# A change to a kernel

A Trainium2 kernel in raw Bass. Each change is traced through the code before it is run; then its result is given, and at the end why.

## The inputs

From the reference program:

~~~python
D_MODEL = 1024
BATCH = 1
SEQ = 256
DEPTH = 2
DEC_BATCH = 1
DEC_SEQ = 64
PAST_LEN = 512
CHUNK = 64
QBLOCK = 128
HEAD_DIM = 64
GROUP_WIDTH = D_MODEL // 4
N_GH = GROUP_WIDTH // HEAD_DIM
RMS_EPS = 1e-6
ROPE_THETA = 10000.0
LRU_WIDTH = GROUP_WIDTH
LRU_BLOCKS = N_GH
LRU_BLOCK = LRU_WIDTH // LRU_BLOCKS
CONV_W = 4
LRU_C = 8.0
MLA_HEADS = N_GH
MLA_Q_RANK = GROUP_WIDTH
MLA_KV_RANK = GROUP_WIDTH // 2
MLA_NOPE = HEAD_DIM
MLA_ROPE = HEAD_DIM // 2
MLA_V = HEAD_DIM
RET_HEADS = N_GH
RET_DK = HEAD_DIM
RET_DV = HEAD_DIM
MLSTM_HEADS = N_GH
MLSTM_DK = HEAD_DIM
MLSTM_DV = HEAD_DIM
FFN_HIDDEN = -(-8 * D_MODEL // (3 * 256)) * 256
IN_SIZES = (LRU_WIDTH, LRU_WIDTH,
            MLA_Q_RANK, MLA_KV_RANK, MLA_ROPE,
            RET_HEADS * RET_DK, RET_HEADS * RET_DK, RET_HEADS * RET_DV, RET_HEADS * RET_DV,
            MLSTM_HEADS * MLSTM_DK, MLSTM_HEADS * MLSTM_DK, MLSTM_HEADS * MLSTM_DV, MLSTM_HEADS * MLSTM_DV,
            2 * MLSTM_HEADS)
~~~

The reference program's inputs, by name, type and shape:

~~~text
x_prompt: float32 [1, 256, 1024]
x_sample: float32 [1, 64, 1024]
cache_mla_ckv: float32 [2, 1, 512, 128]
cache_mla_krope: float32 [2, 1, 512, 32]
state_lru_h: float32 [2, 1, 256]
state_lru_conv: float32 [2, 1, 3, 256]
state_ret: float32 [2, 1, 4, 64, 64]
state_mlstm_C: float32 [2, 1, 4, 64, 64]
state_mlstm_n: float32 [2, 1, 4, 64]
state_mlstm_m: float32 [2, 1, 4]
norm_mix: float32 [2, 1024]
w_in: float32 [2, 1024, 2984]
lru_conv_w: float32 [2, 4, 256]
lru_conv_b: float32 [2, 256]
lru_wa: float32 [2, 4, 64, 64]
lru_ba: float32 [2, 256]
lru_wx: float32 [2, 4, 64, 64]
lru_bx: float32 [2, 256]
lru_lambda: float32 [2, 256]
mla_q_norm: float32 [2, 256]
mla_wq_b: float32 [2, 256, 384]
mla_qn_norm: float32 [2, 64]
mla_qr_norm: float32 [2, 32]
mla_kv_norm: float32 [2, 128]
mla_kr_norm: float32 [2, 32]
mla_wkv_b: float32 [2, 128, 512]
mla_kn_norm: float32 [2, 64]
mlstm_b_if: float32 [2, 8]
out_norm: float32 [2, 1024]
w_out: float32 [2, 1024, 1024]
norm_ffn: float32 [2, 1024]
w_gu: float32 [2, 1024, 5632]
w_down: float32 [2, 2816, 1024]
~~~

## The kernel

This version passes the check below. Parts that the changes do not touch are left out, as marked.

~~~python
from contextlib import ExitStack
import numpy as np
import concourse.bass as bass
from concourse import mybir
ALU = mybir.AluOpType
ACT = mybir.ActivationFunctionType
AX = mybir.AxisListType
F32 = mybir.dt.float32
P = 128
D = 1024
KT = D // P
SEQ, DEC, PAST = 256, 64, 512
DEPTH = 2
T = SEQ + DEC
TP = 384
NT = TP // P
G = 256
H, HD = 4, 64
# ... lines 19 to 25 left out
AW = SEQ + DEC + CONV - 1
# ... lines 27 to 53 left out
def constants():
    parts, at, n = [], {}, 0
# ... lines 56 to 59 left out
        at[name] = (n, a.shape[1])
# ... lines 61 to 66 left out
    pos = np.concatenate([np.arange(SEQ), PAST + np.arange(DEC), np.zeros(TP - T)]).astype(np.float32)
# ... lines 68 to 81 left out
    put("cross", np.concatenate([np.exp((np.arange(DEC)[None, :] + 1.0) * lg[row_head(p)][:, None])
# ... lines 83 to 157 left out
CHUNK_AT = {c[0]: i for i, c in enumerate(CHUNKS)}
# ... lines 159 to 164 left out
def build(nc, I, O):
    with ExitStack() as ctx:
# ... lines 167 to 169 left out
        def sem(name):
            if name not in sems:
                sems[name] = ctx.enter_context(nc.semaphore(name))
            return sems[name]
# ... lines 174 to 181 left out
        hT = sb("hT", [P, KT, TP])
# ... lines 183 to 229 left out
        qlT = view(bstart, 2 * TP).rearrange("p (k n) -> p k n", k=2)
        qls = view(bstart + 2 * TP, 2 * TP).rearrange("p (k n) -> p k n", k=2)
# ... lines 232 to 234 left out
        qT = view(bstart + 896, TP)
# ... lines 236 to 262 left out
        qh = part(H, T)
        kf = part(2, TP)
# ... lines 265 to 267 left out
        vaug = part(NT, H, HD + 1)
# ... lines 269 to 273 left out
        wt = part(2, 576)
        vw = part(2, NT, HD + 1)
        qg = part(H, P)
        ytm_at = wk
        ytm = part(NT, H, HD)
        ybm = part(NT, H, HD)
# ... lines 280 to 304 left out
        pastT = ybm[:, :, :, :].rearrange("p t h e -> p (t h e)")[:, 256:768]
# ... lines 306 to 312 left out
        mift = sb("mift", [P, NT, 64])
        bro = raw[0:H, 3, :]
        mro = sb("mro", [H, T])
        r1 = sb("r1", [H, TP])
        r2 = sb("r2", [H, T])
        r3 = sb("r3", [H, DEC + H])
        nm = sb("nm", [H, TP])
        ctm = sb("ctm", [P, NT, H])
        em = sb("em", [P, NT, H])
        glb = sb("glb", [P, H + 2 * DEC])
# ... lines 323 to 330 left out
        seen = [0] * 8
# ... lines 332 to 334 left out
        before = {}
# ... lines 336 to 345 left out
        def claim(pe, use, l):
            for prev in before[use]:
                if prev is not None:
# ... lines 349 to 363 left out
        def need(eng, name, l, n, k=None):
            assert per.setdefault(name, n) == n, name
            eng.wait_ge(sem(name), l * n + (n if k is None else k))
        def stepper(eng, chain):
            def step(ins, name=None, bank_read=None):
                if bank_read is not None:
                    use, l = bank_read
                    k = banks[use][0]
                    ins.then_inc(read[k], 1)
                    eng.wait_ge(read[k], l * nfill[k] + order[use])
                    return
                k = name or chain
                made[k] = made.get(k, 0) + 1
                ins.then_inc(sem(k), 1)
                eng.wait_ge(sem(k), made[k])
# ... lines 379 to 396 left out
        def row(name, n, src, at=0):
# ... lines 398 to 437 left out
        def _(sp):
            for e in range(2):
                half = slice(e * D // 2, (e + 1) * D // 2)
                sp.dma_start(xtm[:, 1, half], I["x_prompt"][0, P:2 * P, half]).then_inc(sem(f"x_loaded{e}"), 16)
                sp.dma_start(xtm[0:DEC, 2, half], I["x_sample"][0, :, half]).then_inc(sem(f"x_loaded{e}"), 16)
# ... lines 443 to 450 left out
            for l in range(DEPTH):
# ... lines 452 to 455 left out
                for i, (name, which, c0, n) in enumerate(CHUNKS):
# ... lines 457 to 488 left out
            for n, (a, e) in enumerate(((0, 512), (512, 768), (896, 1024), (768, 896))):
# ... lines 490 to 492 left out
                if n < 2:
                    sp.wait_ge(sem("y_out_s"), n + 1)
                    sp.dma_start(O["ys"][0, :, a:e], yout[0:DEC, 2, a:e]).then_inc(sem("y_written"), 16)
# ... lines 496 to 504 left out
        MIX_CHUNKS = [f"f{j}" for j in range(1, FT)] + [f"y{q}_{r}" for q in range(NQ) for r in range(3)]
        def quarters(name, l):
            g = l * NCH + CHUNK_AT[name]
            n = 3 if name.endswith("_2") else 4
            return ring[:, g % SLOTS, 0:n * 512].rearrange("p (k j g n) -> p k j g n", j=2, g=2, n=P), n
        @block.gpsimd
        def _(pool):
            step = stepper(pool, "pool_chain")
            def pair_halves(l):
                need(pool, "normed", l, KT)
                wait_filled(pool, "ql1", l)
                h_at = lambda j, t: hT[:, j::2, t * HT:(t + 1) * HT]
                made_at = sem("pair_halves")
                tt = nc.gpsimd.tensor_tensor
                tt(hp[:, 0], h_at(0, 1), h_at(0, 0), ALU.subtract).then_inc(made_at, 1)
                tt(hp[:, 1], h_at(1, 1), h_at(0, 1), ALU.subtract).then_inc(made_at, 1)
                pool.wait_ge(made_at, 4 * l + 1)
                tt(hp[:, 2], h_at(1, 1), hp[:, 0], ALU.subtract).then_inc(made_at, 1)
                pool.wait_ge(made_at, 4 * l + 3)
                tt(hp[:, 3], h_at(1, 0), hp[:, 2], ALU.subtract).then_inc(made_at, 1)
                pool.wait_ge(made_at, 4 * l + 4)
            def pair_weights(l, i):
                name = PAIRS[i]
                w, _ = quarters(name, l)
                s2, s3, s4 = sums_of(name)
                if i == 0 and l == 0:
                    pool.wait_ge(sem("pair_halves"), 4)
                elif i == 1:
                    wait_filled(pool, "kvr", l)
                    if l == 0:
                        pool.wait_ge(sem("rows_turned"), 3)
                elif name in ("mq", "mk"):
                    wait_used(pool, PAIRS[i - 2], l)
                elif name == "rv":
                    need(pool, "dmx", l, H, 2)
                elif name == "rg":
                    need(pool, "y_d", l, 1)
                    wait_filled(pool, f"do{H - 1}", l)
                    wait_used(pool, "rv", l)
                    step(nc.gpsimd.tensor_tensor(hp4, hT[:, 1::2, 0:HT], hp[:, 2], ALU.subtract))
                wait_chunk(pool, name, l)
                a11, a12, a21, a22 = w[:, :, 0, 0, :], w[:, :, 1, 0, :], w[:, :, 0, 1, :], w[:, :, 1, 1, :]
                tt = nc.gpsimd.tensor_tensor
                step(tt(s3, a11, a21, ALU.subtract))
                step(tt(a21, a21, a22, ALU.add))
                step(tt(s2, a21, a11, ALU.subtract))
                step(tt(s4, a12, s2, ALU.subtract), "mixed")
            def mix_weights(l, i):
                name = MIX_CHUNKS[i]
                w, n = quarters(name, l)
                s2, s3, s4 = (sums[:, i % MSLOTS, s, 0:n, :] for s in range(3))
                if i < MSLOTS:
                    wait_filled(pool, "co3", l)
                else:
                    wait_used(pool, MIX_CHUNKS[i - MSLOTS], l)
                if i == 1:
                    need(pool, "h_sums", l, 4)
                wait_chunk(pool, name, l)
                a11, a12, a21, a22 = w[:, :, 0, 0, :], w[:, :, 1, 0, :], w[:, :, 0, 1, :], w[:, :, 1, 1, :]
                tt = nc.gpsimd.tensor_tensor
                step(tt(s3, a11, a21, ALU.subtract))
                step(tt(a21, a21, a22, ALU.add))
                step(tt(s2, a21, a11, ALU.subtract))
# ... lines 568 to 573 stand in the diff
                pool.dma_start(dst, src, allow_slow_non_contiguous=True).then_inc(sem("out_done"), 16)
            def out_wait(mark):
                pool.wait_ge(sem("out_done"), 16 * mark)
            def load_latents(l):
                pool.dma_start(pckv[:, :, :], I["cache_mla_ckv"][l, 0].rearrange("(a p) c -> p a c", p=P)).then_inc(
                    sem("latents_loaded"), 16)
                pool.dma_start(wqb[:, :, :], I["mla_wq_b"][l].rearrange("(k p) n -> p k n", p=P)).then_inc(
                    sem("latents_loaded"), 16)
# ... lines 582 to 588 stand in the diff
                    wait_chunk(pool, "ql", 0)
                    load_latents(0)
                    pool.wait_ge(sem("cleared_small"), 5)
                    for cdst, csrc in CIN:
                        pool.dma_start(cdst, csrc, allow_slow_non_contiguous=True).then_inc(sem("cin_loaded"), 16)
                    c1 = cat["negmask"][0]
                    pool.dma_start(cst[:, 2 * P:c1], I["consts"][:, 2 * P:c1]).then_inc(sem("consts_loaded"), 16)
                    for cdst, csrc in SMALL[0:4]:
                        pool.dma_start(cdst, csrc, allow_slow_non_contiguous=True).then_inc(sem("consts_loaded"), 16)
                    for cdst, csrc in SMALL[5::2]:
                        pool.dma_start(cdst, csrc, allow_slow_non_contiguous=True).then_inc(sem("tables_loaded"), 16)
                    pool.dma_start(cst[:, c1:], I["consts"][:, c1:]).then_inc(sem("tables_loaded"), 16)
                pair_weights(l, 0)
                if l > 0:
                    pair_halves(l)
                for i in range(1, 4):
                    pair_weights(l, i)
                need(pool, "ckv_new", l, 1)
                out(O["p_ckv"][l, 0].rearrange("(t p) c -> p t c", p=P), ckvn[:, 0:2, :])
                out(O["s_ckv"][l, 0], ckvn[0:DEC, 2, :])
                need(pool, "m_rows", l, 1)
                pool.wait_ge(sem("tables_loaded"), NTABLES + 32 * l)
                for h in range(H):
                    arrived = sem("tables_loaded") if h < 2 else sem("latents_loaded")
                    pool.dma_start(r2b[h], r2[h:h + 1, :].unsqueeze(1).broadcast_to([1, P, T])).then_inc(arrived, 16)
                need(pool, "krope_new", l, 1)
                out(O["p_krope"][l, 0].rearrange("(t p) c -> p t c", p=P), krr[:, 0:2, :])
                out(O["s_krope"][l, 0], krr[0:DEC, 2, :])
                out(O["p_mm"][l].rearrange("b h -> h b"), mro[:, SEQ - 1:SEQ])
                out(O["s_mm"][l].rearrange("b h -> h b"), mro[:, T - 1:T])
                need(pool, "q_ready", l, 1)
                both, first = slice(QD, QD + 2), slice(QD, QD + 1)
                for x, n, masked, val in ((kT, KTILES * P, 64, NEG), (qT, TP, 0, 1.0)):
                    step(nc.gpsimd.memset(x[both, 0:n], 0.0))
                    step(nc.gpsimd.memset(x[both, P + masked:P + masked + 64], val))
                    step(nc.gpsimd.memset(x[first, P + masked:P + masked + 64], 0.0))
                    step(nc.gpsimd.memset(x[first, masked:masked + 64], val))
                pool.wait_ge(sem("out_done"), 16 * nout[0])
                now_made(pool, "b_out")
                def rotate(n):
                    p = n % 2
                    t2 = dmx[:, 0:T]
                    need(pool, "raw_c", l, 4, n + 1)
                    for q in range(4):
                        to, of = slice(32 * q, 32 * q + 32), slice(32 * (q ^ 1), 32 * (q ^ 1) + 32)
                        step(nc.gpsimd.tensor_copy(t2[to], raws[n][of]))
                    step(nc.gpsimd.tensor_tensor(t2, t2, C("sin_f"), ALU.mult))
                    step(nc.gpsimd.tensor_tensor(raws[n], raws[n], C("cos_f"), ALU.mult))
                    if n < 2:
                        for a in range(2):
                            rs = slice(a * HD, (a + 1) * HD)
                            step(nc.gpsimd.tensor_tensor(qh[rs, 2 * p + a, :], raws[n][rs], t2[rs], ALU.add),
                                 "rq_ready" if a else None)
                    else:
                        step(nc.gpsimd.tensor_tensor(kf[:, p, 0:T], raws[n], t2, ALU.add), "rk_ready")
                for grp in "dc":
                    if grp == "c":
                        if l == 0:
                            pool.wait_ge(sem("tables_loaded"), NTABLES)
                        pair_weights(l, PAIRS.index("rg"))
                        need(pool, "decay_d", l, H)
                        wait_filled(pool, f"ds{H - 1}", l)
                        for n in range(4):
                            rotate(n)
                    for h in range(H):
                        if grp == "d" and h == 0:
                            pair_weights(l, PAIRS.index("rv"))
                        need(pool, f"state_{grp}", l, H, h + 1)
                        for s, pre in ((0, "p"), (1, "s")):
                            if grp == "d":
                                out(O[pre + "_mC"][l, 0, h], sst[0:HD, h % 2, s, :])
                                out(O[pre + "_mn"][l, :, h, :], sst[HD:HD + 1, h % 2, s, :])
                            else:
                                out(O[pre + "_ret"][l, 0, h], sst[0:HD, h % 2, s, :])
                        pool.wait_ge(sem("out_done"), 16 * nout[0])
                        now_made(pool, "state_out")
                need(pool, "lru_x_in", l, 1)
                for s, (pre, e) in enumerate((("p", SEQ), ("s", 323))):
                    for k in range(2):
                        out(O[pre + "_lru_conv"][l, 0, :, k * P:(k + 1) * P].rearrange("j p -> p j"),
                            xpad[:, k, e:e + 3])
                need(pool, "lru_scanned", l, 1)
                for s, (pre, e) in enumerate((("p", SEQ - 1), ("s", AW - 1))):
                    for k in range(2):
                        out(O[pre + "_lru_h"][l, :, k * P:(k + 1) * P].rearrange("b p -> p b"),
                            ah[:, k, e:e + 1])
                pool.wait_ge(sem("out_done"), 16 * nout[0])
                now_made(pool, "a_out")
                if l + 1 < DEPTH:
                    wait_filled(pool, "kv2", l)
                    load_latents(l + 1)
                for i in range(MIXES):
                    mix_weights(l, i)
                if l + 1 < DEPTH:
                    wait_filled(pool, f"yc{NQ - 1}", l)
                    for t, val in ((qh[HD:P, 0::2, :], 0.0), (qh[0:HD, 1::2, :], 0.0), (kf[:, :, T:TP], 0.0),
                                   (wt[:, :, T:576], 0.0), (qg[:, :, DEC:P], 0.0), (vaug[:, :, :, HD:HD + 1], 1.0)):
                        step(nc.gpsimd.memset(t, val), "recleared")
            pool.wait_ge(sem("out_done"), 16 * nout[0])
        @block.tensor
        def _(pe):
            mm = nc.tensor.matmul
            def fill(ins, use):
                ins.then_inc(filled[banks[use][0]], 1)
            pe.wait_ge(sem("set_up"), 1)
            for _ in range(WARM):
                mm(ps[:, 7, 0:P], dmx[:, 0:P], dmx[:, 0:P], start=True, stop=True)
            pe.wait_ge(sem("x_cleared"), 1)
            def turn_x(ks):
                pe.wait_ge(sem(f"x_loaded{ks[0] // (KT // 2)}"), 64 if ks[0] == 0 else 48)
                for k in ks:
                    for t in range(NT):
                        ins = nc.tensor.transpose(ps[:, k, t * P:(t + 1) * P], xtm[:, t, k * P:(k + 1) * P], ident)
                    ins.then_inc(sem("pre_filled"), 1)
            turn_x(range(0, KT // 2))
# ... lines 704 to 715 stand in the diff
                ins = mm(bank("ms1", 0, T), C("ones"), hT[:, k, 0:T], start=(k == 0), stop=(k == KT - 1))
            fill(ins, "ms1")
            def norm_sum(use, l):
                claim(pe, use, l)
                for n, k in enumerate((0, KT - 2, KT - 1)):
                    if k >= KT - 2:
                        need(pe, "squared", l, 2 * KT, k + 1)
                    else:
                        pe.wait_ge(sem("sq_six"), l)
                    ins = mm(bank(use, 0, T), C("ones"), hT[:, k, 0:T], start=(n == 0), stop=(k == KT - 1))
                fill(ins, use)
            def feature(use, l, name, c, m, right=hT, ks=range(KT)):
                if ks[0] == 0:
                    claim(pe, use, l)
                    wait_chunk(pe, name, l)
                w = chunk(name, l, 256)
                for k in ks:
                    if right is not hT:
                        if l == 0 and k < KT // 2:
                            pe.wait_ge(sem("cols_ready"), k + 2)
                        else:
                            pe.wait_ge(sem("mix_gained"), l * KT // 2 + k + 1 - (0 if l else KT // 2))
                    ins = mm(bank(use, 0, T, m), w[:, k, c:c + m], right[:, k, 0:T], start=(k == 0), stop=(k == KT - 1))
                if ks[-1] == KT - 1:
                    fill(ins, use)
            def pair_product(name, l, p, opens=False, closes=False):
                w, _ = quarters(name, l)
                s2, s3, s4 = sums_of(name)
                x, at = {1: ("a", 0), 2: ("a", 2), 6: ("a", 1), 5: ("b", 0), 7: ("b", 1), 3: ("c", 0), 4: ("c", 1)}[p]
                use = name + x
                if opens:
                    claim(pe, use, l)
                if p in (3, 5, 6, 7):
                    need(pe, "mixed", l, MADE, PAIRS.index(name) + 1)
                for k in range(KT // 2):
                    left = {1: w[:, k, 0, 0, :], 2: w[:, k, 1, 0, :], 3: s4[:, k, :], 4: w[:, k, 1, 1, :],
                            5: w[:, k, 0, 1, :], 6: s2[:, k, :], 7: s3[:, k, :]}[p]
                    right = {1: hT[:, 2 * k, 0:HT], 2: hT[:, 2 * k + 1, 0:HT], 3: hT[:, 2 * k + 1, HT:T],
                             4: hp[:, 3, k, :] if name != "rg" else hp4[:, k, :],
                             5: hp[:, 0, k, :], 6: hp[:, 2, k, :], 7: hp[:, 1, k, :]}[p]
                    ins = mm(bank(use, at * HT, HT), left, right, start=(opens and k == 0), stop=(k == KT // 2 - 1),
                             skip_group_check=True)
                if closes:
                    fill(ins, use)
            def feature_pair(name, l):
                i = PAIRS.index(name)
                w, _ = quarters(name, l)
                s2, s3, s4 = sums_of(name)
                a, b_, c = f"{name}a", f"{name}b", f"{name}c"
                def one(use, at, left, right, opens=False):
                    for k in range(KT // 2):
                        ins = mm(bank(use, at * HT, HT), left(k), right(k), start=(opens and k == 0),
                                 stop=(k == KT // 2 - 1), skip_group_check=True)
                    return ins
                def half(jj, t):
                    return lambda k: hT[:, 2 * k + jj, t * HT:(t + 1) * HT]
                def half_sum(n):
                    if i == 0:
                        pe.wait_ge(sem("pair_halves"), 4 * l + n)
                    return lambda k: hp[:, n - 1, k, :]
                wait_chunk(pe, name, l)
                claim(pe, a, l)
                if i > 0:
# ... lines 779 to 809 left out
            def value_tiles(which, l, p):
# ... lines 811 to 815 left out
                for t in range(NT):
                    ins = nc.tensor.transpose(bank(u, t * P, P), wt[:, p, t * P:(t + 1) * P], ident)
                fill(ins, u)
            def key_tiles(use, l, ready, n):
                claim(pe, use, l)
                need(pe, ready, l, n)
                for t in range(NT):
                    for p in range(2):
                        ins = nc.tensor.transpose(bank(use, t * G + p * P, P), kf[:, p, t * P:(t + 1) * P], ident)
                fill(ins, use)
            def causal_scores(use, l, h):
                claim(pe, use, l)
                q, k = qh[:, h, :], kf[:, h // 2, :]
# ... lines 829 to 831 left out
            def head_out(use, l, h, wready, e, state, cross, mlstm):
                claim(pe, use, l)
                need(pe, wready, l, H, h + 1)
                w = wt[:, h % 2, :]
                o = lambda t: bank(use, t * e, e)
                mm(o(0), w[:, 0:128], vaug[:, 0, h, 0:e], start=True, stop=True)
                mm(o(1), w[:, 128:256], vaug[:, 0, h, 0:e], start=True, stop=False)
                mm(o(1), w[:, 256:384], vaug[:, 1, h, 0:e], start=False, stop=True)
                mm(o(2), w[:, 448:576], vaug[:, 2, h, 0:e], start=True, stop=False)
                mm(o(2), cross, state, start=False, stop=True)
                for s, tiles in enumerate(((0, 1), (2,))):
# ... lines 843 to 863 left out
            for l in range(DEPTH):
# ... lines 865 to 912 left out
                for t in range(NT):
                    ins = nc.tensor.transpose(bank("mgt", t * P, P, 32 + H), mift[:, t, 0:32 + H], ident)
# ... lines 915 to 945 left out
                for n, src in enumerate((r1, nm)):
# ... lines 947 to 951 left out
                mm(bank("gx", 0, H), C("ones", H), r3[:, DEC:DEC + H], start=True, stop=True)
                for p in range(2):
                    ins = mm(bank("gx", H + p * DEC, DEC), C("pairrow", H)[:, p * P:(p + 1) * P], r3[:, 0:DEC],
# ... lines 955 to 977 left out
                for h in range(H):
# ... lines 979 to 991 left out
                    head_out(f"do{h}", l, h, "w_d", HD + 1, ct[:, l, h, :], qg[:, h, :], True)
# ... lines 993 to 1027 left out
                def weigh_values(h):
# ... lines 1029 to 1034 left out
                    for i in range(4):
                        mm(bank(u, 128, 64, DEC), pT[:, 512 + i * P:512 + i * P + DEC], vb[:, 3 + i, h, :],
                           start=(i == 0), stop=False)
                    fill(mm(bank(u, 128, 64, DEC), pT[0:64, 384:384 + DEC], vb[0:64, 2, h, :], start=False, stop=True), u)
# ... lines 1039 to 1082 left out
                for h in range(H):
# ... lines 1084 to 1089 left out
                    head_out(f"co{h}", l, h, "w_c", HD, s0c[:, l, h // 2, :], qg[:, h, :], False)
                    if h == 0:
                        turn_out("bT", l, ybm, "y_b")
# ... lines 1093 to 1144 left out
                def hidden_units(j):
# ... lines 1146 to 1153 left out
                    def h_sum(n, made_n):
                        def right(k):
                            if j == 1 and k == 0:
                                need(pe, "h_sums", l, 4, made_n)
                            return hT[:, 2 * k, HT:T] if n is None else h3[:, n, k, :]
# ... lines 1159 to 1179 left out
                def turn_y(t, ks, b_, at, ready):
                    w = P if t < 2 else DEC
                    need(pe, "x_new", DEPTH - 1, 2 * KT, KT + ready)
                    for n, k in enumerate(ks):
                        ins = nc.tensor.transpose(ps[0:w, b_, at + n * P:at + (n + 1) * P], xT[:, k, t * P:t * P + w], ident)
                    ins.then_inc(sem("y_turned"), 1)
                for q in range(NQ):
# ... lines 1187 to 1193 left out
                    for r in range(3):
# ... lines 1195 to 1203 left out
                        def a_sum(n, r=r):
                            return lambda k: aT[:, 2 * (4 * r + k), HT:T] if n is None else a3[:, 4 * r + k, n, :]
# ... lines 1206 to 1249 left out
        def _(act):
# ... lines 1251 to 1261 left out
            def rsqrt_(l, dst, src, n, rows_=P, name=None, use=None, tmp=None):
                tmp = dst if tmp is None else tmp
# ... lines 1264 to 1290 left out
            for l in range(DEPTH):
# ... lines 1292 to 1300 left out
                def key_stats(tiles, n0):
                    for n, i in enumerate(tiles):
# ... lines 1303 to 1345 left out
                def value_copy(which, grp, p):
                    u = f"{which}t{p}"
                    wait_filled(act, u, l)
                    step(A(vaug[:, :, 2 * p:2 * p + 2, 0:HD],
# ... lines 1350 to 1369 left out
                for n in range(4):
                    rs = slice(n % 2 * HD, n % 2 * HD + HD)
                    step(A(qh[rs, n, :], raw[rs, n // 2, :], ACT.Copy), "mq_ready")
# ... lines 1373 to 1375 left out
                for p in range(2):
                    step(A(kf[:, p, 0:T], raw[:, 2 + p, :], ACT.Copy, scale=0.125), "mk_ready")
# ... lines 1378 to 1384 left out
                step(A(glb[:, :], bank("gx", 0, H + 2 * DEC), ACT.Exp), "glb")
                now_read(act, "gx")
                wait_filled(act, "mkt", l)
                step(A(ktm[:, :, :].rearrange("p t n -> p (t n)"), bank("mkt", 0, NT * G), ACT.Copy), "ktm_d")
                now_read(act, "mkt")
                def raw_copy(n):
                    u = ("rq0", "rq1", "rk0", "rk1")[n]
                    wait_filled(act, u, l)
                    step(A(raws[n], bank(u, 0, T), ACT.Copy, scale=1.0 if n < 2 else 0.125), "raw_c")
                    now_read(act, u)
                raw_copy(0)
                for h in range(H):
                    need(act, "dmx", l, H, h + 1)
                    d = dh[:, h % 2, :]
                    step(A(d[:, 0:256], dmx[:, 0:256], ACT.Exp, bias=ctm[:, 0, h:h + 1]))
                    step(A(d[:, 256:384], dmx[:, 256:384], ACT.Exp, bias=ctm[:, 1, h:h + 1]))
                    step(A(d[:, 448:512], dmx[:, 448:512], ACT.Exp, bias=ctm[:, 2, h:h + 1]), "decay_d")
                    if h > 0:
                        raw_copy(h)
                def keys_copy(h):
                    wait_filled(act, f"bk{h}", l)
                    if h > 0:
                        wait_filled(act, f"bs{h - 1}", l)
                    step(A(kT[0:QD, :], bank(f"bk{h}", 0, KTILES * P, QD), ACT.Copy), "kT")
                    now_read(act, f"bk{h}")
                def exponentials(h):
                    need(act, "probs_max", l, H, h + 1)
                    if h > 0:
                        wait_filled(act, f"bp{h - 1}", l)
                    for n, (a, w_) in enumerate(((0, 128), (128, 256), (448, 576))):
                        ins = A(pr[:, a:a + w_], bank(f"bs{h}", a, w_), ACT.Exp,
                                bias=small[:, 128 + 3 * h + n:129 + 3 * h + n],
                                accum_out=small[:, 140 + 3 * h + n:141 + 3 * h + n])
                        step(ins, "probs" if n == 2 else None)
                    now_read(act, f"bs{h}")
                def probs_copy(h):
                    wait_filled(act, f"bp{h}", l)
                    if h > 0:
                        wait_filled(act, f"bo{h - 1}", l)
                    u = f"bp{h}"
                    step(A(pT[:, 0:384], bank(u, 0, 384), ACT.Copy))
                    step(A(pT[0:64, 384:512], bank(u, 384, 128, 64), ACT.Copy))
                    step(A(pT[:, 512:1024], bank(u, 512, 512), ACT.Copy), "pT")
                    now_read(act, u)
                def conv_input(k):
                    step(A(xpad[:, k, 259:262], cols[:, ROWS["conv0"] + l * 6 + k:ROWS["conv0"] + l * 6 + k + 5:2], ACT.Copy))
                    wait_filled(act, f"lx{k}", l)
                    step(A(xpad[:, k, 3:259], bank(f"lx{k}", 0, SEQ), ACT.Copy))
                    step(A(xpad[:, k, 262:326], bank(f"lx{k}", SEQ, DEC), ACT.Copy), "xpad")
                    now_read(act, f"lx{k}")
                def gelu_input(k):
                    wait_filled(act, f"lg{k}", l)
                    step(A(lg[:, k, 0:SEQ], bank(f"lg{k}", 0, SEQ), ACT.Copy))
                    step(A(lg[:, k, AS:AW], bank(f"lg{k}", SEQ, DEC), ACT.Copy), "lg")
                    now_read(act, f"lg{k}")
                keys_copy(0)
                wait_filled(act, f"do{H - 1}", l)
                keys_copy(1)
                exponentials(0)
                pair_first("rv")
                need(act, "yms_d", l, 1)
                rsqrt_(l, yst[:, 1, :], yst[:, 0, :], HD, name="yrstd_d")
                probs_copy(0)
# ... lines 1448 to 1456 stand in the diff
                probs_copy(2)
                exponentials(3)
                probs_copy(3)
                pair_first("rg")
                need(act, "ri_arg", l, 4)
                sigmoid(ri[:, :, :, :].rearrange("p g k n -> p (g k n)"), one_c[:, :], "ri")
                wait_filled(act, "rkt", l)
                step(A(ktm[:, :, :].rearrange("p t n -> p (t n)"), bank("rkt", 0, NT * G), ACT.Copy), "ktm_c")
                now_read(act, "rkt")
                need(act, "yms_b", l, 1)
                rsqrt_(l, yst[:, 4, :], yst[:, 3, :], HD, name="yrstd_b")
                fl = lambda x: x[:, :, :].rearrange("p k n -> p (k n)")
                need(act, "ay", l, 1)
                step(A(fl(aw), fl(ay), ACT.Exp), "aw")
                step(A(fl(an), fl(aw), ACT.Ln), "an")
                need(act, "rg_arg", l, 1)
                sigmoid(raw[:, 0:2, :].rearrange("p k n -> p (k n)"), one_c[:, :], "rg_sig")
                gelu_input(0)
                if l == 0:
                    act.wait_ge(sem("lam"), 2)
                for t in range(2):
                    step(A(aa[:, t, :], ri[:, 0, t, :], ACT.Exp, scale=c8[:, 2 * l + t:2 * l + t + 1]))
                need(act, "ln_args", l, 1)
                step(A(fl(ln3), fl(ln3), ACT.Ln), "ln_done")
                gelu_input(1)
                need(act, "av", l, 1)
                step(A(fl(aw), fl(aw), ACT.Exp, scale=0.5), "au")
                need(act, "gelu_arg", l, 1)
                sigmoid(fl(gg), one_c[:, :], "gelu_sig")
                need(act, "lru_scanned", l, 1)
                step(A(fl(an), fl(ah), ACT.Square), "h_sq")
                need(act, "yms_c", l, 1)
                rsqrt_(l, yst[:, 1, :], yst[:, 0, :], HD, name="yrstd_c")
                for t in range(2):
                    wait_filled(act, f"am{t}", l)
                    rsqrt_(l, aw[:, t, :], bank(f"am{t}", 0, AW), 1, name="a_rstd", use=f"am{t}")
                squares(l, 1)
                norm_stat("ms2", l)
                act.preload_act_table_set("silu_and_others")
                need(act, "arena_f", l, 1)
                def gate_silu(j):
                    need(act, "gate_in", l, FT, j + 1)
                    if j >= 2:
                        need(act, "gated", l, FT, j - 1)
                    step(A(ps[:, 6 + j % 2, 0:T], cb[:, j % 2, 0:T], ACT.Silu), "silu")
                for j in range(1, FT):
                    wait_filled(act, f"fa{j}", l)
                    step(A(p1c[:, j % 2, :], bank(f"fa{j}", 0, HT), ACT.Copy), "p1_copied")
                    gate_silu(j - 1)
                gate_silu(FT - 1)
                act.preload_act_table_set("natural_log_exp_and_others")
                for q in range(NQ):
                    if l == DEPTH - 1 and q == NQ - 1:
                        for t in range(2):
                            act.wait_ge(sem("y_turned"), t + 1)
                            step(A(yout[:, t, 0:512], ps[:, 6 + t, :], ACT.Copy), "y_out")
                        act.wait_ge(sem("y_turned"), 3)
                        step(A(yout[0:DEC, 2, 0:512], ps[0:DEC, 0, :], ACT.Copy), "y_out_s")
                        act.wait_ge(sem("y_turned"), 5)
                        step(A(yout[:, 0:2, 512:768], ps[:, 1, :].rearrange("p (t n) -> p t n", t=2), ACT.Copy), "y_out")
                        act.wait_ge(sem("y_turned"), 6)
                        step(A(yout[0:DEC, 2, 512:768], ps[0:DEC, 2, 0:256], ACT.Copy), "y_out_s")
                    if l + 1 < DEPTH and q == NQ - 1:
                        past_copy(l + 1)
                    wait_filled(act, f"ya{q}", l)
                    step(A(p1c[:, q % 2, :], bank(f"ya{q}", 0, HT), ACT.Copy), "p1_copied")
                    if q > 0 and l + 1 < DEPTH:
                        squares(l + 1, 0, range(2 * q - 2, 2 * q))
                        mix_gains(l + 1, range(2 * q - 2, 2 * q))
            act.wait_ge(sem("y_turned"), 7)
            step(A(yout[0:DEC, 2, 768:1024], ps[0:DEC, 0, 0:256], ACT.Copy), "y_out_s")
            act.wait_ge(sem("y_turned"), 9)
            step(A(yout[:, 0:2, 896:1024], ps[:, 1, 0:256].rearrange("p (t n) -> p t n", t=2), ACT.Copy), "y_out")
            act.dma_start(O["ys"][0, :, 768:1024], yout[0:DEC, 2, 768:1024]).then_inc(sem("y_written"), 16)
        @block.vector
        def _(dve):
            step = stepper(dve, "dve_chain")
            v = nc.vector
            step(v.memset(dmx[:, 0:P], 0.0), "set_up")
            step(v.memset(eps_c[:, :], EPS), "set_up")
# ... lines 1537 to 1550 stand in the diff
                    step(v.scalar_tensor_tensor(out=hT[:, k, 0:T], in0=xT[:, k, :], scalar=col(gain, l * KT + k),
                                                in1=rstd[:, :], op0=ALU.mult, op1=ALU.mult), "normed")
            def rope_t(x, out, heads):
                c2 = C("cos_t").rearrange("p (t n) -> p t n", t=NT)
                sn = C("sin_t").rearrange("p (t n) -> p t n", t=NT)
                if heads:
                    c2 = c2.unsqueeze(2).broadcast_to([P, NT, H, 32])
                    sn = sn.unsqueeze(2).broadcast_to([P, NT, H, 16])
                    lo, hi = (lambda a: a[:, :, :, 0:16]), (lambda a: a[:, :, :, 16:32])
                else:
                    lo, hi = (lambda a: a[:, :, 0:16]), (lambda a: a[:, :, 16:32])
                return c2, sn, lo, hi
            def group_tail(l, grp, y, stat):
                step(v.tensor_tensor(ysq[:, :, :, :].rearrange("p t h e -> p (t h) e"),
                                     y[:, :, :, :].rearrange("p t h e -> p (t h) e"),
                                     y[:, :, :, :].rearrange("p t h e -> p (t h) e"), ALU.mult))
                step(v.tensor_reduce(yst[:, stat, :], ysq[:, :, :, :].rearrange("p t h e -> p (t h) e"), AX.X, ALU.add),
                     f"yms_{grp}")
            def group_tail2(l, grp, y, stat):
                need(dve, f"yrstd_{grp}", l, 1)
                yv = y[:, :, :, :].rearrange("p t h e -> p (t h) e")
                step(v.tensor_tensor(yv, yv, yst[:, stat + 1, :].unsqueeze(2).broadcast_to([P, NT * H, HD]), ALU.mult),
                     f"y_{grp}")
            def group_out(l, use, k0, gated_):
                wait_filled(dve, use, l)
                for p in range(2):
                    gain = col("out_norm", l * KT + k0 + p)
                    if gated_:
                        ins = v.scalar_tensor_tensor(out=mixT[:, k0 + p, :], in0=bank(use, p * 512, T), scalar=gain,
                                                     in1=gate[:, p, :], op0=ALU.mult, op1=ALU.mult)
                    else:
                        ins = v.tensor_scalar(mixT[:, k0 + p, :], bank(use, p * 512, T), gain, None, ALU.mult)
                    if p == 0:
                        step(ins)
                    else:
                        step(ins, f"mix{k0 // 2}")
                now_read(dve, use)
            def lam_begin():
                lam = cols[:, ROWS["lam"]:ROWS["lam"] + DEPTH * 2]
                step(v.scalar_tensor_tensor(out=lamt[:, 0, :], in0=lam, scalar=-1.0, in1=lam, op0=ALU.mult, op1=ALU.max), "lam")
                step(v.memset(gq[:, :], SCALE))
                step(v.scalar_tensor_tensor(out=gq[0:HD, :], in0=cols[0:HD, ROWS["qn"]:ROWS["qn"] + DEPTH], scalar=SCALE,
                                            in1=cols[0:HD, ROWS["kn"]:ROWS["kn"] + DEPTH], op0=ALU.mult, op1=ALU.mult))
            def lam_log1p(part):
                lam = cols[:, ROWS["lam"]:ROWS["lam"] + DEPTH * 2]
                z, s, s2, acc = (lamt[:, i, :] for i in (1, 0, 2, 3))
                if part == 0:
                    dve.wait_ge(sem("lam_exp"), 1)
                    step(v.tensor_scalar(s2, z, 2.0, None, ALU.add))
                    step(v.reciprocal(acc, s2))
                    step(v.tensor_tensor(s, z, acc, ALU.mult))
                    step(v.tensor_tensor(s2, s, s, ALU.mult))
                    step(v.tensor_scalar(acc, s2, 1.0 / 15, None, ALU.mult))
                for n in ((13, 11, 9), (7, 5, 3))[part]:
                    step(v.scalar_tensor_tensor(out=acc, in0=acc, scalar=1.0 / n, in1=s2, op0=ALU.add, op1=ALU.mult))
                if part == 1:
                    step(v.scalar_tensor_tensor(out=acc, in0=acc, scalar=1.0, in1=s, op0=ALU.add, op1=ALU.mult))
                    step(v.tensor_scalar(s2, lam, -1.0, 0.0, ALU.mult, ALU.max))
                    step(v.scalar_tensor_tensor(out=acc, in0=acc, scalar=2.0, in1=s2, op0=ALU.mult, op1=ALU.add))
                    step(v.tensor_scalar(c8[:, :], acc, -LRU_C, None, ALU.mult))
                    step(v.tensor_scalar(c16[:, :], acc, -2 * LRU_C, None, ALU.mult), "lam")
            def state_tables():
                dve.wait_ge(sem("rows_turned"), 3)
                step(v.tensor_copy(ct[:, :, :, 0:HD], ps[:, 3, :].rearrange("p (l h d) -> p l h d", l=DEPTH, h=H)), "ct_ready")
            for l in range(DEPTH):
# ... lines 1616 to 1623 left out
                def key_copies(tiles, n0):
                    for n, i in enumerate(tiles):
# ... lines 1626 to 1666 left out
                def scans():
# ... lines 1668 to 1672 left out
                    step(v.tensor_tensor(r1[:, 0:T], gif[:, :], bro[:, :], ALU.subtract))
                    step(v.tensor_tensor(r2[:, :], bro[:, :], mro[:, :], ALU.subtract))
                    step(v.tensor_scalar(r3[:, 0:DEC], r2[:, SEQ:T], m0[:, l:l + 1], None, ALU.add))
                    step(v.tensor_scalar(r3[:, DEC:DEC + H], ident[0:H, 0:H], r3[:, DEC - 1:DEC], None, ALU.mult))
                    step(v.tensor_scalar(nm[:, 0:T], mro[:, :], -1.0, None, ALU.mult), "m_rows")
                def latent_sum():
                    step(v.memset(qlT[:, :, T:TP], 0.0), "qlat")
                    step(v.memset(qls[:, 0, T:TP], 0.0))
# ... lines 1681 to 1697 left out
                step(v.tensor_copy(mift[:, :, :].rearrange("p t (g n) -> p t g n", g=2)[:, :, :, 0:H],
# ... lines 1699 to 1768 left out
                for p in range(2):
                    step(v.tensor_tensor(qg[:, 2 * p:2 * p + 2, 0:DEC], qh[:, 2 * p:2 * p + 2, SEQ:T],
                                         glb[:, H + p * DEC:H + (p + 1) * DEC].unsqueeze(1).broadcast_to([P, 2, DEC]),
                                         ALU.mult), "qg_d" if p else None)
                wait_bank_read(dve, "rT", l)
                def tails(h, src, e):
                    end = src[:, 255::128].unsqueeze(2).broadcast_to([P, NT, e])
                    return v.tensor_tensor(vw[:, h % 2, :, 0:e], vaug[:, :, h, 0:e], end, ALU.mult)
# ... lines 1777 to 1816 left out
                for h in range(H):
                    need(dve, "decay_d", l, H, h + 1)
                    wait_filled(dve, f"ds{h}", l)
                    for a, n in SCORE_PARTS:
                        step(v.tensor_tensor(wt[:, h % 2, a:a + n], bank(f"ds{h}", a, n), dh[:, h % 2, a:a + n], ALU.mult))
# ... lines 1822 to 1832 left out
                step(v.memset(wt[:, :, T:TP], 0.0), "wt_pad")
                def carry_c():
                    need(dve, "rq_ready", l, 2)
                    cr = C("cross").rearrange("p (k n) -> p k n", k=2)
                    for p in range(2):
                        step(v.tensor_tensor(qg[:, 2 * p:2 * p + 2, 0:DEC], qh[:, 2 * p:2 * p + 2, SEQ:T],
                                             cr[:, p, :].unsqueeze(1).broadcast_to([P, 2, DEC]), ALU.mult),
                             "qg_c" if p else None)
                def queries(h):
# ... lines 1842 to 1844 left out
                    step(v.tensor_scalar(qT[0:QD, :], bank(f"bq{h}", 0, TP, QD), gq[0:QD, l:l + 1], None, ALU.mult), "qT")
                    now_read(dve, f"bq{h}")
                def maxima(h):
                    wait_filled(dve, f"bs{h}", l)
                    for n, (a, w_) in enumerate(((0, 128), (128, 256), (448, 576))):
                        step(v.tensor_reduce(small[:, 128 + 3 * h + n:129 + 3 * h + n], bank(f"bs{h}", a, w_), AX.X, ALU.max,
                                             negate=True), "probs_max" if n == 2 else None)
                def b_out(h):
# ... lines 1853 to 1856 left out
                    step(v.tensor_tensor(ybm[:, 0:2, h, :], bank(f"bo{h}", 0, 128).rearrange("p (t e) -> p t e", t=2),
                                         rs3[:, 0:2].unsqueeze(2).broadcast_to([P, 2, HD]), ALU.mult))
                    step(v.tensor_scalar(ybm[0:DEC, 2, h, :], bank(f"bo{h}", 128, 64, DEC), rs3[0:DEC, 2:3], None, ALU.mult),
# ... lines 1860 to 1868 left out
                def gates_in(t):
                    for g_, u in enumerate((f"ga{t}", f"gx{t}_")):
# ... lines 1871 to 1907 left out
                group_tail(l, "b", ybm, 3)
                dec = C("decay").rearrange("p (h n) -> p h n", h=H)
                need(dve, "vaug_c", l, 2)
                def c_out(h):
# ... lines 1912 to 1916 left out
                    step(v.scalar_tensor_tensor(out=sst[0:HD, h % 2, 1, :], in0=s0n[:, l, h, :],
                                                scalar=float(np.exp(DEC * LG[h])),
                                                in1=bank(u, 264, 64, HD), op0=ALU.mult, op1=ALU.add), "state_c")
                    now_read(dve, u)
                def weights_c(h):
                    step(tails(h, dec[:, h, :], HD))
                    wait_filled(dve, f"cs{h}", l)
                    for a, n in SCORE_PARTS:
                        step(v.tensor_tensor(wt[:, h % 2, a:a + n], bank(f"cs{h}", a, n), dec[:, h, a:a + n], ALU.mult),
# ... lines 1926 to 1931 left out
                group_tail2(l, "b", ybm, 3)
# ... lines 1933 to 2085 left out
_OUTS = [("yp", (1, SEQ, D)), ("ys", (1, DEC, D))]
_OUTS += [(f"{s}_{n}", (DEPTH, 1) + f(t)) for s, t in (("p", SEQ), ("s", DEC)) for n, f in _STATES]
# ... lines 2088 to 2106 left out
~~~

## The check

Each version is built for the chip and then run in the instruction-level simulator with its race detector on. The run must end, and the outputs must be finite and agree with the reference within bounds. A version can fail by a data race, a semaphore race, a deadlock, NaN or inf, wrong values, a read of memory that it has not written, or a refusal by the build. The simulator fills memory that was never written with NaN and refuses most reads of bytes that still belong to an earlier tile.

## Change 1, to the kernel above

~~~diff
--- before.py
+++ after.py
@@ -568,6 +568,8 @@
                 step(tt(s4, a12, s2, ALU.subtract), "mixed")
             for n, t in enumerate((rows[:, :], cin[:, :, :, :, :], ct[:, :, :, :], wa[:, :, :, :], wx[:, :, :, :])):
                 nc.gpsimd.memset(t, 0.0).then_inc(sem("cleared_small"), 1)
+            for t, val in ((qh[:, :, :], 0.0), (vaug[:, :, :, HD:HD + 1], 1.0), (ybm[DEC:P, 2, :, :], 0.0)):
+                nc.gpsimd.memset(t, val).then_inc(sem("cleared_wide"), 1)
             nout = [0]
             def out(dst, src):
                 nout[0] += 1
@@ -582,7 +584,7 @@
                 pool.dma_start(wkvb[:, :], I["mla_wkv_b"][l]).then_inc(sem("latents_loaded"), 16)
             for l in range(DEPTH):
                 if l == 0:
-                    for n in range(2):
+                    for n in range(3):
                         pool.wait_ge(sem("squared"), 2 * n + 2)
                         step(nc.gpsimd.tensor_tensor(hT[:, 2 * n, 0:T], hT[:, 2 * n, 0:T], hT[:, 2 * n + 1, 0:T], ALU.add),
                              "sq_pairs")
@@ -704,12 +706,12 @@
             turn_x(range(KT // 2, KT))
             pe.wait_ge(sem("x_turned"), 1)
             claim(pe, "ms1", 0)
-            for n, k in enumerate((0, 2, 4, 5, 6, 7)):
-                if n == 4:
+            for n, k in enumerate((0, 2, 4, 6, 7)):
+                if n == 2:
                     pe.wait_ge(sem("gain_rows"), 16)
                     nc.tensor.transpose(ps[:, 0, 0:NGAIN], rows[0:NGAIN, :], ident[0:NGAIN, 0:NGAIN]).then_inc(
                         sem("rows_turned"), 1)
-                if n < 2:
+                if n < 3:
                     pe.wait_ge(sem("sq_pairs"), n + 1)
                 else:
                     need(pe, "squared", 0, 2 * KT, k + 1)
@@ -1448,9 +1450,9 @@
                 conv_input(0)
                 exponentials(1)
                 keys_copy(2)
+                probs_copy(1)
                 for p in range(2):
                     value_copy("rv", "c", p)
-                probs_copy(1)
                 exponentials(2)
                 keys_copy(3)
                 conv_input(1)
@@ -1537,14 +1539,12 @@
             step(v.memset(one_c[:, :], 1.0), "set_up")
             step(v.memset(xtm[DEC:P, 2, :], 0.0), "x_cleared")
             step(v.memset(hT[:, :, T:TP], 0.0), "x_cleared")
-            for t in (mift[:, :, :], kf[:, :, T:TP], wt[:, :, T:576], qg[:, :, DEC:P], r1[:, T:TP], nm[:, T:TP],
-                      qh[:, :, :]):
+            for t in (mift[:, :, :], kf[:, :, T:TP], wt[:, :, T:576], qg[:, :, DEC:P], r1[:, T:TP], nm[:, T:TP]):
                 step(v.memset(t, 0.0))
-            step(v.memset(vaug[:, :, :, HD:HD + 1], 1.0))
-            step(v.memset(ybm[DEC:P, 2, :, :], 0.0))
             for k in range(KT):
                 dve.wait_ge(sem("pre_filled"), k + 1)
                 step(v.tensor_copy(xT[:, k, :], ps[:, k, 0:T]), "x_turned")
+            dve.wait_ge(sem("cleared_wide"), 3)
             def normalise(l, gain):
                 need(dve, "rstd", l, 2, 1)
                 for k in range(KT):
~~~

### Trace

1. The hunks in order.
- Hunk 1 (pool): adds three memsets, `qh[:, :, :]` to 0, `vaug[:, :, :, HD:HD + 1]` to 1, `ybm[DEC:P, 2, :, :]` to 0. Each increments the new semaphore `cleared_wide` by 1.
- Hunk 2 (pool): the layer-0 pair loop goes from `range(2)` to `range(3)`. It touches `hT[:, 4]`, `hT[:, 5]`, `squared`, `sq_pairs`.
- Hunk 3 (PE): the `ms1` sum runs over k = 0, 2, 4, 6, 7. The gain transpose into `ps[:, 0, 0:NGAIN]` moves from n == 4 to n == 2. The `sq_pairs` wait covers n < 3.
- Hunk 4 (ACT): `probs_copy(1)` moves ahead of `value_copy("rv", "c", p)`. It touches `pT`, `vaug` and the banks `bp1`, `bo0`, `rvt0`, `rvt1`.
- Hunk 5 (DVE): removes the same three memsets and adds `dve.wait_ge(sem("cleared_wide"), 3)` after the `x_turned` loop.

2. Legality and counts of the new memsets. `qh`, `vaug` and `ybm` come from `part(...)`. The pool's `recleared` block already memsets `qh` halves and the same `vaug` column, so these are SBUF operands that pool can reach. `ybm[DEC:P, 2]` covers partitions 64 to 127. `cleared_wide` receives exactly three increments, all outside the layer loop, and has one wait, at 3. Only the full count meets that wait, so no semaphore race arises there. The removed DVE steps carried only their own `dve_chain` waits. The stepper counts those through `made`, so later values shrink consistently.

3. Neighbours on pool. The five `cleared_small` memsets come before, on `rows`, `cin`, `ct`, `wa`, `wx`, with no wait between them and the new three. The Trainium skill, "GPSIMD Engine Reference", warns that consecutive Pool instructions are no barrier between the cores. An overlap between these targets would therefore be unordered. The three new targets are separate `part` allocations. The definitions of the five earlier tensors are left out. The next pool instructions wait on `squared` and write `hT`, which is its own `sb` tensor.

4. Who touches the cleared bytes later, and is each access behind the clear?
- `qh`: ACT writes `qh[rs, n, :]` under `mq_ready` from `raw`, well into layer 0. Those projections read normalised `hT`. `normalise` increments `normed` and is called inside DVE's layer loop, after the new `cleared_wide` wait. The chain is pool clear, DVE wait, `normed`, PE, ACT.
- `vaug` column HD: read by `head_out` and `tails`, both behind the same chain.
- `ybm[DEC:P, 2]`: read by DVE's `group_tail(l, "b", ybm, 3)`, later on the queue that holds the wait.

5. Early aliases of the cleared bytes. Before the change the clears were ordered ahead of `x_turned` 1. Now they are ordered ahead of what follows DVE's new wait and no longer ahead of `x_turned` 1. Does anything touch these bytes earlier?
- `pastT` is `ybm` flattened, columns 256:768. Tile t = 2 is columns 2·256 = 512 to 768, so `pastT` overlaps the cleared region on partitions 64 to 127.
- For later layers ACT calls `past_copy(l + 1)`, and the name suggests it is the writer of `pastT`. Its body and its layer-0 call are left out.
- If that layer-0 write was ordered after the old clear only through `x_turned`, it would now be unordered with pool's clear.
- Whether `xtm` shares the arena with these `part` views is also left out.
The printed lines show no such access, so this stays an open risk and not a finding.

6. The pair loop by hand.
- n = 0 waits `squared` ≥ 2 and adds `hT[:, 1]` into `hT[:, 0]`, giving `sq_pairs` 1.
- n = 1 waits ≥ 4 and adds 3 into 2, giving 2.
- n = 2 waits ≥ 6 and adds 5 into 4, giving 3.
PE's `need(pe, "squared", 0, 2 * KT, k + 1)` shows that square k is count k + 1, so 6 covers k = 5. Each `step` waits for its own `sq_pairs` value, with `made` running 1, 2, 3.

7. The `ms1` sum by hand.
- n = 0, k = 0: `sq_pairs` ≥ 1, `start=True`.
- n = 1, k = 2: `sq_pairs` ≥ 2.
- n = 2, k = 4: `sq_pairs` ≥ 3.
- n = 3, k = 6: `squared` ≥ 7.
- n = 4, k = 7: `squared` ≥ 8, `stop=True`.
The terms are (0+1), (2+3), (4+5), 6, 7, so all eight squares appear once. `normalise` later overwrites `hT[:, 4]` and `hT[:, 5]` after `rstd`, which follows the `ms1` fill. That fill follows `sq_pairs` 3, so pool's read and write are complete by then.

8. The moved gain transpose writes bank 0. It now follows `gain_rows` ≥ 16, `sq_pairs` ≥ 2 and `x_turned` ≥ 1, where it used to follow `squared` ≥ 6. Which earlier readers of bank 0 exist?
- DVE's copy of `ps[:, 0, 0:T]` is `x_turned` 1, closed by `pe.wait_ge(sem("x_turned"), 1)`.
- If ACT squares from `ps[:, 0]`, that read is `squared` 1. It is covered through pool's wait at 4 and `sq_pairs` 2.
`rows` is ordered by `gain_rows`, as its wait moves together with the transpose.

9. Could the transpose clear the written-bits of `ms1`? The Trainium skill, "PSUM — Partial Sum Buffer", states that a first matmul clears the bits of its whole bank. In the passing code the transpose sat in the middle of the group, after k = 0, 2, 4, 5. If `ms1` shared bank 0, a start in the middle of the group would have broken the partial sum and the passing code could not have passed, so `ms1` lies in another bank. The earlier position changes nothing for those bits. `rows_turned` increments keep their PE order.

10. Deadlock in the opening. DVE waits on three pool memsets that have no waits before them. Pool's third pair needs `squared` 6, which needs only `turn_x`. PE blocks on `gain_rows` earlier, but all `turn_x` calls precede it. Pool's `wait_chunk(pool, "ql", 0)` and DMAs come after `squared` 6 instead of 4. The old PE sum already needed `squared` 6 before any layer work. The squares' own waits are left out, and no printed line makes them depend on those loads.

11. The ACT reorder. `probs_copy(1)` waits for `bp1` and `bo0` to be filled. Can either fill need something that `value_copy("rv", ...)` produces?
- `bo0` needs `pT` from `probs_copy(0)`, which is earlier.
- `bp1` needs the probabilities from `exponentials(1)`, also earlier.
- A cycle would form if PE claimed for `bp1` or `bo0` a bank held by `rvt0` or `rvt1`, or issued a `vaug_c` consumer before them. The bank table and most of PE's lines 993 to 1082 are left out.
- The printed `vaug_c` wait on DVE stands after `group_tail(l, "b", ...)`, which is past all the heads of group b.
The counts of `pT` and `vaug_c` keep their own order. The `vaug` write only moves later, still behind `wait_filled(act, f"do{H - 1}", l)`.

12. Weighing. The printed lines show no certain fault: the sum is complete, the semaphore values match, and bank 0 is guarded. Two possible faults rest on unseen lines. The first to be met would be a race between the `ybm` clear and an early `pastT` write. The second would be a bank cycle from the ACT reorder. The riskiest new access is pool's memset of `ybm[DEC:P, 2, :, :]`, closed for its printed reader by `dve.wait_ge(sem("cleared_wide"), 3)`. The forecast is a pass, with moderate confidence.

Verdict before the run: it passes the check (chance of passing: 62 in 100).

### Result

The version failed with a data race.

~~~text
RaceCondition: Serialization hazard (Pool instruction with Q7 core 4 writing SBUF partitions 64-79 then Pool instruction with Q7 core 0 writing SBUF partitions 64-79): the earlier instruction is Pool instruction #11 and engine Pool is only synchronized with Pool instructions through #4 when the current instruction issues; two Q7 cores both reading, or both writing, the same 16 SBUF partitions at the same time can corrupt data and hang the Pool engine (seen on trn2 hardware). Make the Pool engine wait for the earlier instruction's completion before it issues the current one.
Earlier instruction:
I-393 :  PL Memset out=[dt.float32@work_set+4160:[[10770, 128], [65, 12]]] mode=Const constant=1065353216  update:S[cleared_wide]++1
Current instruction:
I-394 :  PL Memset out=[dt.float32@work_set+699666:[[10770, 64], [1, 256]]] mode=Const constant=0  update:S[cleared_wide]++1
~~~

## Trying a fix

The message names two Pool memsets. Instruction #11, the earlier, writes 1 to the `vaug` column over 128 partitions, so Q7 core 4 serves partitions 64-79. The current one clears `ybm[DEC:P, 2, :, :]`, which starts at partition 64. Cores are counted from the start partition, so core 0 serves 64-79. Pool is synchronized only through #4: the added loop increments `cleared_wide` without waiting on it. Separate targets do not help, since the hazard is two cores on the same partitions. The line that set it off is `nc.gpsimd.memset(t, val).then_inc(sem("cleared_wide"), 1)`. The same slip follows it: the first `hT` add spans all partitions and waits only for `squared`. A repair needs a completion wait before and after the `ybm` memset; `step` under the same name supplies both.

~~~diff
--- before.py
+++ after.py
@@ -570,5 +570,5 @@
                 nc.gpsimd.memset(t, 0.0).then_inc(sem("cleared_small"), 1)
             for t, val in ((qh[:, :, :], 0.0), (vaug[:, :, :, HD:HD + 1], 1.0), (ybm[DEC:P, 2, :, :], 0.0)):
-                nc.gpsimd.memset(t, val).then_inc(sem("cleared_wide"), 1)
+                step(nc.gpsimd.memset(t, val), "cleared_wide")
             nout = [0]
             def out(dst, src):
~~~

Pool now waits for counts 1, 2 and 3 in turn, so `vaug` is complete before `ybm` starts, and `ybm` before the `hT` add. DVE's wait for 3 still matches three increments. The memsets depend on no other engine, so the waits add no cycle. Faults that the first one may have hidden remain possible: an early access aliasing the moved clears, likely through `pastT`, or a bank cycle from the ACT reorder. A pass is more likely than not. Chance of passing: 77 in 100.

The patched version passed the check.

The run confirms that waits around the `ybm` memset clear the message; the patched version was not run on a chip. The patch cures the fault but adds more order than needed: `qh` and `vaug` both start at partition 0, so this rule does not need the wait at 1 between them. The wait at 3, which guards the following `hT` add, was not tested alone; the add's `squared` wait rests partly on left-out lines.

## Why change 1 failed

The rule comes from the message: two Q7 cores must not both read, or both write, the same 16 partitions at once, and the bytes may be disjoint. By the message a chip can be harmed: corruption and a Pool hang seen on trn2. Before the change these clears ran on DVE, which has no Q7 cores, and pool's own partition-shifted `recleared` memsets go through `step`, which waits after each one.

The trace in hindsight. Step 3 went wrong. It cited the no-barrier warning, then closed on bytes: "The three new targets are separate `part` allocations." It did not ask which core serves which partitions in each instruction. Step 2 had already noted that "`ybm[DEC:P, 2]` covers partitions 64 to 127", and no step compared that start with the full-height `vaug` memset just before it.

The printed code showed the difference: the other printed pool compute instructions with a shifted start (`recleared`, `rotate`, the `QD` memsets) go through `step`, while this one had no wait for a pool memset's completion on either side. Step 3's dismissal of the following `hT` add rests on the same assumption. Step 12 was wrong that "The printed lines show no certain fault": the three memset lines without waits show one. It picked the right access but closed it only for its DVE reader, and neither of the two possible faults it named is the one that was met.

The code behind the open risks of steps 5 and 11 (`pastT`, the ACT reorder) is still in the patched version, and the check, which that version passed, raised neither.

To carry over. When memsets or other compute instructions are moved to Pool and issued without waits, compare the start partitions of the instructions that can be in flight together, not only their bytes. Where two of them would put different Q7 cores on the same 16 partitions, both reading or both writing, the later one must be ordered after the completion of the earlier.
